# A change to a kernel

A Trainium2 kernel in raw Bass. Each change is traced through the code before it is run; then its result is given, and at the end why.

## The inputs

From the reference program:

~~~python
D_MODEL = 2048
BATCH = 1
SEQ = 256
DEPTH = 1
CHUNK = 64
N_MEM = 256
N_BRANCH = 3
D_CONV = D_MODEL // 2
CONV_WIDTH = 31
ATTN_HEAD_DIM = 64
D_ATTN = D_MODEL // 2
N_ATTN_HEADS = D_ATTN // ATTN_HEAD_DIM
LEFT_CHUNKS = 8
BAND = LEFT_CHUNKS + 1
MAX_REL = 256
N_MEM_HEADS = 4
D_MEM = D_MODEL // 2
MEM_HEAD_DIM = D_MEM // N_MEM_HEADS
D_FF = ((8 * D_MODEL // 3 + 255) // 256) * 256
FFN_CONV_WIDTH = 3
D_IN = 2 * D_CONV + 3 * D_ATTN + D_MEM + N_BRANCH * D_MODEL
SPLITS = (2 * D_CONV, 2 * D_CONV + 3 * D_ATTN, 2 * D_CONV + 3 * D_ATTN + D_MEM)
EPS = 1e-6
NEG_INF = -1e30
HEAD_DIM = 64
N_MIXERS = 4
HEADS_PER_MIXER = 8
GROUP_WIDTH = HEADS_PER_MIXER * HEAD_DIM
MIX_WIDTH = N_MIXERS * GROUP_WIDTH
N_HEADS_TOTAL = N_MIXERS * HEADS_PER_MIXER
SCALE = HEAD_DIM ** -0.5
REL_BUCKETS = 32
REL_MAX_DIST = 2048
DILATED_CONFIGS = ((128, 1), (512, 4), (2048, 16))
SWA_WINDOW = 128
SWA_KV_HEADS = 2
MOBA_BLOCK = 256
MOBA_TOPK = 3
NSA_KV_HEADS = 2
NSA_CMP_BLOCK = 32
def setup_inputs(seed=0):
    out = dict(first_inputs(seed))
    for name, value in second_inputs(seed + 1).items():
        if name != "x":
            out[name + "_2"] = value
    return out
def setup_inputs(seed=0):
    import zlib
    import numpy as np
    out = dict(_drawn_inputs(seed))
    spreads = {}
    factors = {'mem_norm_g': 7.987,
     'gate_b': 2.787,
     'conv_b': 2.804,
     'conv_ln_b': 5.496,
     'rel_bias': 4.691,
     'ffn_conv_b': 2.709,
     'norm1_g_2': 8.0,
     'norm2_g_2': 3.362,
     'nsa_pe_k_2': 8.0,
     'nsa_cmp_w1_k_2': 2.932,
     'nsa_cmp_w2_k_2': 2.779,
     'sinks_2': 64.0,
     'mix_norm_g_2': 8.0,
     'final_g_2': 7.968}
    for name, (base, spread) in spreads.items():
        noise = np.random.default_rng([zlib.crc32(name.encode()), seed]).standard_normal(out[name].shape)
        drawn = base * np.exp(spread * noise) if base else spread * noise
        out[name] = __import__('jax').numpy.asarray(drawn.astype(out[name].dtype))
    for name, factor in factors.items():
        out[name] = (out[name] * factor).astype(out[name].dtype)
    return out
~~~

## The kernel

This version passes the check below. Parts that the changes do not touch are left out, as marked.

~~~python
from contextlib import ExitStack, contextmanager
import numpy as np
import concourse.bass as bass
from concourse import mybir
F32 = mybir.dt.float32
F32R = mybir.dt.float32r
U32 = mybir.dt.uint32
ALU = mybir.AluOpType
ACT = mybir.ActivationFunctionType
AX = mybir.AxisListType
P = 128
S = 256
D = 2048
DC = D // P
HALF = D // 2
HC = HALF // P
TAPS = 31
PAD = TAPS - 1
DFF = 5632
FC = DFF // P
G1 = FC // 4
NE = 16
EPS = 1e-6
NEG = -1e30
NCMP = (S - 32) // 16 + 1
RAW = 2
SPL = 4
AHEAD = SPL - 1
POOLC = 75
PHASES = [("km", HC, "A"), ("vm", HC, "A"), ("qm", HC, "A"), ("q", HC, "A"), ("k", HC, "A"),
# ... lines 31 to 42 left out
OWN = owners()
NT = len(OWN)
BASE = {}
# ... lines 46 to 49 left out
PARAMS = [("mem_norm_g", 16), ("mix_norm_g", 16), ("ffn_norm_g", 16), ("final_norm_g", 16),
# ... lines 51 to 53 left out
PCOL = {}
# ... lines 55 to 58 left out
NPAR = _at
class Tile:
    def __init__(self, k, i=None, n=0, body=None):
        self.k, self.i, self.n, self.body = k, i, n, k if body is None else body
    def __add__(self, m):
        return Tile(self.k + m, self.i, self.n, self.body)
    def plus(self, value, slope):
        return value if self.i is None else value + slope * self.i
    def count(self):
        return self.plus(self.k + 1, self.n)
    def emptied(self, who):
        if self.i is None:
            return OWN[:max(self.k + 1, 0)].count(who)
        each = OWN[self.body:self.body + self.n].count(who)
        if each == 0:
            return OWN[:self.k + 1 + self.n].count(who)
        return OWN[:self.k + 1 + self.n].count(who) - each + each * self.i
class Tally:
    def __init__(self, sem):
        self.sem, self.n, self.i, self.per = sem, 0, None, 0
    def value(self):
        return self.n if self.i is None else self.n + self.per * self.i
    def add(self, ins):
        ins.then_inc(self.sem, 1)
        self.n += 1
        return self.value()
    @contextmanager
    def loop(self, i, per, rounds):
        self.i, self.per, began = i, per, self.n
        yield
        assert self.n - began == per, (self.n - began, per)
        self.i, self.n = None, began + per * rounds
def wait(eng, sem, value):
    if not isinstance(value, int) or value > 0:
        eng.wait_ge(sem, value)
KV_ORDER = [0, 4, 1, 5, 2, 6, 3, 7]
MEM_UNITS = [dict(kind="mem", q=2 * h, k=2 * h, v=2 * h) for h in range(4)]
LOCAL_UNITS = [dict(kind="local", q=h // 2, half=h % 2, k=h // 2, v=h // 2, head=h) for h in range(16)]
def second_units():
# ... lines 98 to 105 left out
    for h in range(8):
        g = KV_ORDER[h]
        base = dict(q=12 + h // 2, half=h % 2, row=24 + g)
        out.append(dict(kind="causal", k=10, v=10, gate=3 * g + 1, part=0, **base))
        out.append(dict(kind="causal", k=11, v=11, gate=3 * g + 2, part=1, **base))
        out.append(dict(kind="cmp", k=None, v=None, gate=3 * g, part=2, **base))
    return out
SECOND_UNITS = second_units()
ALL_UNITS = MEM_UNITS + LOCAL_UNITS + SECOND_UNITS
def bias_dmas(unit):
    return {"mem": 0, "cmp": 0, "local": 4}.get(unit["kind"], 2)
def bias_total(u):
    return sum(bias_dmas(x) for x in ALL_UNITS[u % 2:u + 1:2])
NORMS = [("mem", 16), ("x", 16), ("lnmean", 8), ("lnvar", 8), ("ffn", 16), ("final", 16),
         ("norm1", 16), ("mixa", 4), ("mixb", 4), ("mixc", 4), ("mixd", 4), ("norm2", 16), ("final2", 16)]
NORM_AT = {n: k for k, (n, _) in enumerate(NORMS)}
PRE_AT, _at = {}, 0
for _name, _n in NORMS:
    PRE_AT[_name] = _at
    _at += 0 if _name == "lnmean" else _n
SQ_AT, _at = {}, 0
for _name, _n in NORMS:
    SQ_AT[_name] = _at
    _at += 0 if _name == "lnmean" else _n // 4
SPLITS = [("mem", 16), ("x", 16), ("oa", 8), ("om", 8), ("cv", 8), ("merged", 16), ("ffn", 16),
          ("norm1", 16), ("mixa", 4), ("mixb", 4), ("mixc", 4), ("mixd", 4), ("norm2", 16)]
SPLIT_AT, _at = {}, 0
for _name, _n in SPLITS:
    SPLIT_AT[_name] = (_at, _n)
    _at += _n
def split_end(name):
    return sum(SPLIT_AT[name])
ADA_STEPS = {step: j for j, step in enumerate([0, 2, 3, 5, 6, 8, 9, 11])}
def build(nc, tiles, ada_tiles, x_d, mem_d, params_d, rel_rev, onehot_d, maskrow_d, ident_d,
          cmpmask_d, tab_d, sinks_d, rbias_d, router_d, gd_d, w1_d, w2_d, pe_d, grp_d, out, fbias_d, comb_d):
    with ExitStack() as ctx:
        def sb(name, shape, dt=F32):
            return ctx.enter_context(nc.sbuf_tensor(name, shape, dt))
        def ps(name, shape):
            return ctx.enter_context(nc.psum_tensor(name, shape, F32))
        def sem(name):
            return ctx.enter_context(nc.semaphore(name))
        raw = sb("raw", [P, RAW, 2048])
        w_hi = sb("w_hi", [P, SPL, 2048], F32R)
        w_lo = sb("w_lo", [P, SPL, 2048], F32R)
        a_hi = sb("a_hi", [P, DC, S], F32R)
        a_lo = sb("a_lo", [P, DC, S], F32R)
        h_hi = sb("h_hi", [P, 4, S], F32R)
        h_lo = sb("h_lo", [P, 4, S], F32R)
        pool = sb("pool", [P, POOLC, S])
        par = sb("par", [P, NPAR])
        ones = sb("ones", [P, P])
        ident = sb("ident", [P, P])
        small = sb("small", [P, 724])
        rstd = sb("rstd", [P, S])
        var = sb("var", [P, S])
        mod = sb("mod", [P, 96])
        scale1 = sb("scale1", [P, DC])
        scale2 = sb("scale2", [P, DC])
        cact = sb("cact", [P, DC])
        idx = sb("idx", [P, 8], U32)
        psT = ps("psT", [P, 2, 1024])
        psS = ps("psS", [P, 2, 512])
        psP = ps("psP", [P, 512])
        psO = ps("psO", [P, 512])
        psN = psO[:, 0:S]
        landed = [sem(f"tile_landed{s}") for s in range(RAW)]
        hi_done, lo_done, used = sem("tile_hi_done"), sem("tile_lo_done"), sem("tile_multiplied")
        emptied = {"A": sem("sums_emptied_act"), "D": sem("sums_emptied_dve")}
        L = {n: sem(f"loaded_{n}") for n in
             ("par", "mem", "x", "x_again", "ident", "tables", "sinks", "w1", "cmp", "gd", "router", "comb")}
        names = ["ones_set", "squares_ready", "sums_part", "variance_ready", "std_ready", "normed_ready",
                 "act_hi_ready", "act_lo_ready", "scores_ready", "max_ready", "exp_ready", "recip_ready",
                 "probs_ready", "probs_transposed", "probs_copied", "pv_ready", "head_out", "centered",
                 "conv_in", "conv_done", "dve_step", "merged_ready", "taps_done",
                 "silu_done", "pairs_read", "hidden_hi", "hidden_lo", "ada_used", "ada_added", "ada_scaled", "ada_summed",
                 "ada_sums", "ada_copied", "bias_rows", "bias_rows_copied",
                 "bias_rows_stored", "gd_hi", "gd_lo", "gd_sums", "gd_ready", "cmp_in", "cmp_hidden",
                 "cmp_gelu", "cmp_tanh", "cmp_out", "cmp_ready", "cv_silu", "router_hi",
                 "router_lo", "router_sums", "affinity", "combine", "combine_tr", "combine_copied",
                 "combine_stored", "y_ready", "output_stored", "final_ready", "masks_set", "c_act",
                 "first_out", "mean_sums", "cmp_sums", "cmp_out_used"]
        W = {n: sem(n) for n in names}
        bias_landed = [sem(f"bias_landed{i}") for i in range(2)]
        ada_landed = [sem(f"ada_landed{i}") for i in range(2)]
        def pc(name, j=None, n=1):
            at, width = PCOL[name]
            if j is None:
                return par[:, at:at + width]
            return par[:, at + j:at + j + n] if isinstance(j, int) else par[:, bass.ds(j + at, n)]
        def chunks(a, n):
            return pool[:, a:a + n, :]
        def flat(a, n):
            return pool[:, a:a + n, :].rearrange("p c s -> p (c s)")
        X, MEMX, KM, VM = 0, 16, 32, 40
        QM, Q, CV = 48, 56, 64
        K, V = 16, 24
        SQ = 64
        SQLN = 48
        GLU = 44
        B0, B1, B2 = 0, 16, 32
        H = 32
        ADA, ADACC = 0, 16
        US, YS, HF = 20, 25, 48
        PRE = 0
        Q2, K2, V2, W1, KP = 0, 16, 48, 64, 30
        SC1, SC2 = (0, 8, 12), (60, 28, 68)
        Y, COMB, ES = 0, 16, 52
        GDRAW, RRAW = 60, 60
        slots = flat(CV, 11)[:, 0:(HC + 1) * (S + PAD)].rearrange("p (c s) -> p c s", c=HC + 1)
        hp = slots[:, 1:HC + 1, :]
        cv = slots[:, 0:HC, 0:S]
        def one(name, src, c):
            return cv[:, c, :] if name in ("cv", "lnvar") else pool[:, src + c, :]
        us = flat(US, 5)[:, 0:4 * (S + 2)].rearrange("p (c s) -> p c s", c=4)
        _cols = [0]
        def col(n):
            _cols[0] += n
            return small[:, _cols[0] - n:_cols[0]]
        mx, nmx, den, rden = col(8), col(8), col(8), col(8)
        sinks, esink = col(8), col(8)
        gd = col(48)
        cm_add, cm_mul = col(2 * NCMP), col(2 * NCMP)
        zero = col(1)
        kc_sb = col(NCMP)
        vc_sb = col(P)[0:NCMP, :]
        rb, grp = col(NE), col(NE)
        aff = col(2 * NE)
        w8, m8, gi = col(8), col(8), col(1)
        score, emask, comb = col(NE), col(NE), col(2 * NE)
        iota = col(NE)
        c_x, c_u, c_g = col(2 * NCMP), col(2 * NCMP), col(2 * NCMP)
        def gate_col(part, qt, j):
            return gd[:, 24 * qt + j:24 * qt + j + 1]
        block = ctx.enter_context(nc.Block())
        @block.sync
        def _(sp):
            def load_tile(t):
                wait(sp, lo_done, (t + -RAW).count())
                sp.dma_start(raw[:, t.k % RAW, :], tiles[t.k if t.i is None else t.i * t.n + t.k])\
                    .then_inc(landed[t.k % RAW], 16)
            def toeplitz(dst, dram, base, rows, cols, slot):
                sp.dma_start(dst, bass.AP(dram.tensor, base, [[dram.shape[2] - 1, rows], [1, cols]]))\
                    .then_inc(bias_landed[slot], 16)
# ... lines 250 to 264 left out
            def load_tiles(first, end):
                with sp.Fori(0, (end - first) // 4) as i:
                    for k in range(4):
                        load_tile(Tile(first + k, i, 4))
# ... lines 269 to 285 left out
        def _(act):
            def split(t):
                if t.i is None and t.k >= NT:
                    return
                wait(act, used, (t + -SPL).count())
                act.wait_ge(landed[t.k % RAW], t.plus(16 * (t.k // RAW + 1), 16 * (t.n // RAW)))
                nc.scalar.activation(w_hi[:, t.k % SPL, :], raw[:, t.k % RAW, :], ACT.Copy).then_inc(hi_done, 1)
            def sums(t, n=S):
                act.wait_ge(used, t.count())
                return psT[:, t.k % 2, 0:n]
            def linear(name, n, dest, scale):
                peeled = 4 if name == "km" else 0
                for k in range(peeled):
                    split(Tile(k + AHEAD))
                    nc.scalar.activation(pool[:, dest + k, :], sums(Tile(k)), ACT.Copy, scale=scale)\
                        .then_inc(emptied["A"], 1)
                with act.Fori(0, (n - peeled) // 4) as i:
                    for k in range(4):
                        t = Tile(BASE[name] + peeled + k, i, 4)
                        split(t + AHEAD)
                        nc.scalar.activation(pool[:, bass.ds(i * 4 + (dest + peeled + k), 1), :], sums(t), ACT.Copy,
                                             scale=scale).then_inc(emptied["A"], 1)
            def others(name, n):
                with act.Fori(0, n // 4) as i:
                    for k in range(4):
                        split(Tile(BASE[name] + k, i, 4) + AHEAD)
            def norm(name, src, sq=SQ):
                n = dict(NORMS)[name]
                for g in range(n // 4):
                    at = SQ_AT[name] + g
                    wait(act, W["sums_part"], at - 1)
                    nc.scalar.activation(chunks(sq + 4 * (at % 2), 4), (cv[:, 4 * g:4 * g + 4, :] if name == "lnvar" else chunks(src + 4 * g, 4)),
                                         ACT.Square).then_inc(W["squares_ready"], 1)
                act.wait_ge(W["variance_ready"], NORM_AT[name] + 1)
                nc.scalar.activation(var[:, :], var[:, :], ACT.Sqrt).then_inc(W["std_ready"], 1)
            def hi(name, src, dst, bias=None, pre=None):
                for c in range(SPLIT_AT[name][1]):
                    if pre:
                        act.wait_ge(W["normed_ready"], PRE_AT[pre] + c + 1)
                    nc.scalar.activation(a_hi[:, dst + c, :], one(name, src, c), ACT.Identity,
                                         bias=zero if bias is None else bias[:, c:c + 1])\
                        .then_inc(W["act_hi_ready"], 1)
# ... lines 328 to 362 left out
            act.wait_ge(W["ones_set"], 3)
            norm("mem", MEMX)
            for k in range(AHEAD):
                split(Tile(k))
# ... lines 367 to 369 left out
            act.wait_ge(L["x"], 16)
            norm("x", X)
            act.wait_ge(used, BASE["qm"])
            hi("x", X, 0, pre="x")
# ... lines 374 to 390 left out
                for k in range(12):
                    t = Tile(BASE["gates"] + k, i, 12)
                    split(t + AHEAD)
                    nc.scalar.activation(pool[:, bass.ds(12 * i + k, 1), :], sums(t), ACT.Sigmoid,
                                         bias=pc("gate_b", 12 * i + k)).then_inc(emptied["A"], 1)
            hi("oa", Q, 8)
            hi("om", QM, 0)
            act.wait_ge(W["centered"], 1)
            act.wait_ge(W["act_lo_ready"], split_end("om"))
            norm("lnvar", CV, SQLN)
            others("ya", HC)
            for c in range(HC):
                act.wait_ge(W["normed_ready"], PRE_AT["lnvar"] + c + 1)
                nc.scalar.activation(cv[:, c, :], cv[:, c, :], ACT.Silu,
                                     bias=pc("ln_b", c)).then_inc(W["cv_silu"], 1)
            act.wait_ge(W["cv_silu"], HC)
            act.wait_ge(used, BASE["ym"])
            hi("cv", CV, 8)
            others("ym", HC)
            others("yc", HC)
            act.wait_ge(W["merged_ready"], 2 * HC)
            hi("merged", B1, 0)
            others("wo", DC)
            act.wait_ge(emptied["D"], OWN[:BASE["ffn"]].count("D"))
            norm("ffn", H)
            act.wait_ge(used, BASE["ffn"])
            hi("ffn", PRE, 0, pre="ffn")
            def ada_scale(j, g):
                act.wait_ge(ada_landed[j % 2], 64 * g + 16 * (j // 2 + 1))
                for r in range(2):
                    part = flat(ADA + 8 * (j % 2) + 4 * r, 4)
                    ins = nc.scalar.activation(part, part, ACT.Copy, scale=cact[:, 2 * j + r:2 * j + r + 1])
                ins.then_inc(W["ada_scaled"], 1)
            def ffn_up(t, g, half, row):
                for k in range(4):
                    split(t + k + AHEAD)
                    f = 8 * g + (4 * half + k)
                    if k % 2 == 0:
                        act.wait_ge(W["pairs_read"], 4 * g + (2 * half + k // 2 + 1))
                    src = sums(t + k)
                    nc.scalar.activation(us[:, k, 2:2 + S], src, ACT.Copy)
                    nc.scalar.activation(pool[:, YS + k, :], src, ACT.Identity, scale=row("fconv_w", 2 * 88 + f),
                                         bias=row("fconv_b", f)).then_inc(emptied["A"], 1)
                    if k % 2:
                        act.wait_ge(W["taps_done"], 8 * g + (4 * half + k + 1))
                        nc.scalar.activation(pool[:, YS + k, :], pool[:, YS + k, :], ACT.Silu)\
                            .then_inc(W["silu_done"], 1)
                    if isinstance(g, int):
                        ada_scale(4 * half + k, 0)
                    elif 8 * half + k in ADA_STEPS:
                        ada_scale(ADA_STEPS[8 * half + k], g)
            def expert_up(t, g, half, row):
                for k in range(4):
                    split(t + k + AHEAD)
                    if k % 2 == 0:
                        act.wait_ge(W["pairs_read"], 4 * g + (4 * G1 + 2 * half + k // 2 + 1))
                    nc.scalar.activation(pool[:, ES + k, :], sums(t + k), ACT.Copy if k % 2 else ACT.Silu)\
                        .then_inc(emptied["A"], 1)
            def hidden_hi(t, g, before):
                act.wait_ge(W["pairs_read"], 4 * g + (4 * before + 6))
                act.wait_ge(used, t.count())
                nc.scalar.activation(h_hi[:, :, :], chunks(HF, 4), ACT.Copy).then_inc(W["hidden_hi"], 1)
            def groups(name, up, n, before, ada):
                b = BASE[name]
                for half in range(2):
                    up(Tile(b + 4 * half), 0, half, pc)
                hidden_hi(Tile(b + 7), 0, before)
                with act.Fori(0, n - 1) as i:
                    t = Tile(b + 8, i, 12)
                    up(t, i + 1, 0, pc)
                    for k in range(4):
                        split(t + 4 + k + AHEAD)
                        if ada and 4 + k in ADA_STEPS:
                            ada_scale(ADA_STEPS[4 + k], i + 1)
                    up(t + 8, i + 1, 1, pc)
                    hidden_hi(t + 11, i + 1, before)
                for k in range(4):
                    split(Tile(b + 12 * n - 4 + k) + AHEAD)
                    if ada:
                        ada_scale(2 * k, n)
                        ada_scale(2 * k + 1, n)
            act.wait_ge(L["par"], 16)
            nc.scalar.activation(cact[:, :], pc("c"), ACT.Silu).then_inc(W["c_act"], 1)
            act.wait_ge(W["c_act"], 1)
            groups("ffn", ffn_up, G1, 0, True)
            act.wait_ge(emptied["D"], OWN[:BASE["q2"]].count("D"))
            norm("final", H)
            act.wait_ge(W["normed_ready"], PRE_AT["norm1"])
            norm("norm1", H)
            act.wait_ge(used, BASE["q2"])
            hi("norm1", PRE, 0, bias=mod[:, 0:16], pre="norm1")
            linear("q2", 16, Q2, 1.0 / 8)
            linear("k2", 12, K2, 1.0)
            linear("v2", 8, V2, 1.0)
            act.wait_ge(L["gd"], 16)
            hflat = h_hi[:, :, :].rearrange("p c s -> p (c s)")
            nc.scalar.activation(hflat[:, 0:384], flat(GDRAW, 2)[:, 0:384], ACT.Copy).then_inc(W["gd_hi"], 1)
            for k in range(4):
                t = Tile(BASE["mixed2"] + k)
                split(t + AHEAD)
                nc.scalar.activation(pool[:, V2 + 8 + k, :], sums(t), ACT.Copy).then_inc(emptied["A"], 1)
            act.wait_ge(W["gd_sums"], 1)
            nc.scalar.activation(gd, psO[:, 0:48], ACT.Sigmoid).then_inc(W["gd_ready"], 1)
            for r in range(2):
                act.wait_ge(W["cmp_gelu"], 2 * r + 1)
                nc.scalar.activation(c_u, c_u, ACT.Tanh, scale=float(np.sqrt(2 / np.pi)))\
                    .then_inc(W["cmp_tanh"], 1)
            attend(SECOND_UNITS, 20, SC2)
            act.wait_ge(W["head_out"], 52)
            for m in range(4):
                name = "mix" + "abcd"[m]
                norm(name, Q2 + 4 * m)
                hi(name, Q2 + 4 * m, 4 * m, pre=name)
            others("wout", DC)
            act.wait_ge(emptied["D"], OWN[:BASE["moe"]].count("D"))
            norm("norm2", H)
            act.wait_ge(used, BASE["moe"])
            hi("norm2", PRE, 0, bias=mod[:, 48:64], pre="norm2")
# ... lines 509 to 515 left out
            act.wait_ge(W["first_out"], DC)
            norm("final2", H)
        @block.tensor
        def _(pe):
            def begin(t):
                pe.wait_ge(lo_done, t.count())
                for who in "AD":
                    wait(pe, emptied[who], (t + -2).emptied(who))
            def three(ps_out, w, x_hi, x_lo, k, first, last):
                slot = w.k % SPL
                wh, wl = w_hi[:, slot, k * P:k * P + P], w_lo[:, slot, k * P:k * P + P]
                nc.tensor.matmul(ps_out, wh, x_hi, start=first, stop=False)
                nc.tensor.matmul(ps_out, wh, x_lo, start=False, stop=False)
                return nc.tensor.matmul(ps_out, wl, x_hi, start=False, stop=last)
            def feature_major(t):
                begin(t)
                for k in range(DC):
                    last = three(psT[:, t.k % 2, 0:S], t, a_hi[:, k, :], a_lo[:, k, :], k, k == 0, k == DC - 1)
                last.then_inc(used, 1)
# ... lines 535 to 546 left out
            def half_width(t, a):
                begin(t)
                for n in range(2):
                    for k in range(HC):
                        last = three(psT[:, t.k % 2, n * S:n * S + S], t, a_hi[:, a + k, :], a_lo[:, a + k, :],
                                     HC * n + k, k == 0, k == HC - 1)
                last.then_inc(used, 1)
            def down(t):
                begin(t)
                for n in range(4):
                    for k in range(4):
                        last = three(psT[:, t.k % 2, n * S:n * S + S], t, h_hi[:, k, :], h_lo[:, k, :],
                                     4 * n + k, k == 0, k == 3)
                last.then_inc(used, 1)
            def tiles_of(name, n, multiply, *args):
                peeled = 4 if name in ("km", "ya") else 0
                for k in range(peeled):
                    multiply(Tile(BASE[name] + k), *args)
                with pe.Fori(0, (n - peeled) // 4) as i:
                    for k in range(4):
                        multiply(Tile(BASE[name] + peeled + k, i, 4), *args)
            def norm(name, sq=SQ):
                n = dict(NORMS)[name]
                wait(pe, W["variance_ready"], NORM_AT[name])
                for g in range(n // 4):
                    at = SQ_AT[name] + g
                    pe.wait_ge(W["squares_ready"], at + 1)
                    for c in range(4):
                        last = nc.tensor.matmul(psN, ones[:, :], pool[:, sq + 4 * (at % 2) + c, :],
                                                start=g == 0 and c == 0, stop=g == n // 4 - 1 and c == 3)
                    last.then_inc(W["sums_part"], 1)
            def outs_before(units, u):
                return sum(x.get("part") in (None, 2) for x in units[:u])
            def attend(units, at, scratch, q0, k0, v0, outs):
                n = len(units)
                for u in range(n + 4):
                    if u < n:
                        unit, slot = units[u], (at + u) % 2
                        mem = u >= 2 and units[u - 2]["kind"] == "mem"
                        wait(pe, W["exp_ready"] if mem else W["max_ready"], at + u - 1)
                        for qt in range(2):
# ... lines 588 to 618 left out
                    if u >= 4:
                        v = u - 4
                        unit, slot = units[v], (at + v) % 2
                        pe.wait_ge(W["probs_copied"], at + v + 1)
                        part = unit.get("part")
                        if part in (None, 0):
                            wait(pe, W["head_out"], outs + outs_before(units, v))
                        pT = flat(scratch[1] + 2 * slot, 2)
# ... lines 627 to 634 left out
                        else:
                            vv = pool[:, v0 + unit["v"], :]
                            nc.tensor.matmul(psO[:, 0:S], vv[:, 0:P], pT[:, 0:S], start=part in (None, 0), stop=False)
                            last = nc.tensor.matmul(psO[:, P:S], vv[:, P:S], pT[:, S:S + P], start=False,
                                                    stop=part is None)
                        last.then_inc(W["pv_ready"], 1)
            pe.wait_ge(W["ones_set"], 3)
            norm("mem")
            pe.wait_ge(W["act_lo_ready"], split_end("mem"))
            tiles_of("km", HC, feature_major)
            tiles_of("vm", HC, token_major)
            norm("x")
            pe.wait_ge(W["act_lo_ready"], split_end("x"))
            tiles_of("qm", HC, feature_major)
# ... lines 649 to 661 left out
            for c in range(HC):
                last = nc.tensor.matmul(psN, ones[:, :], cv[:, c, :], start=c == 0, stop=c == HC - 1)
            last.then_inc(W["mean_sums"], 1)
            norm("lnvar", SQLN)
            pe.wait_ge(W["act_lo_ready"], split_end("oa"))
            tiles_of("ya", HC, half_width, 8)
            pe.wait_ge(W["act_lo_ready"], split_end("om"))
            tiles_of("ym", HC, half_width, 0)
            pe.wait_ge(W["act_lo_ready"], split_end("cv"))
            tiles_of("yc", HC, half_width, 8)
            pe.wait_ge(W["act_lo_ready"], split_end("merged"))
            tiles_of("wo", DC, feature_major)
            norm("ffn")
            pe.wait_ge(W["act_lo_ready"], split_end("ffn"))
            def ada_reduce(g):
                pe.wait_ge(W["ada_used"], 8 * g + 8)
                for m in range(8):
                    last = nc.tensor.matmul(psP[:, m:m + 1], flat(ADACC, 4)[:, m * P:m * P + P], ones[:, 0:1],
                                            start=True, stop=True)
                last.then_inc(W["ada_sums"], 1)
            def groups(name, n, before, ada):
                b = BASE[name]
                for k in range(8):
                    feature_major(Tile(b + k))
                with pe.Fori(0, n - 1) as i:
                    t = Tile(b + 8, i, 12)
                    for k in range(4):
                        feature_major(t + k)
                        if ada and k == 0:
                            ada_reduce(i)
                    pe.wait_ge(W["hidden_lo"], i + (before + 1))
                    for k in range(4):
                        down(t + 4 + k)
                    for k in range(4):
                        feature_major(t + 8 + k)
                if ada:
                    ada_reduce(n - 1)
                pe.wait_ge(W["hidden_lo"], before + n)
                for k in range(4):
                    down(Tile(b + 12 * n - 4 + k))
            groups("ffn", G1, 0, True)
            norm("final")
            ada_reduce(G1)
            pe.wait_ge(L["tables"], 48)
            pe.wait_ge(W["ada_copied"], G1 + 1)
            nc.tensor.matmul(psP[0:32, :], flat(Q2, 1)[0:32, 0:32], flat(Q2 + 1, 2)[0:32, :], start=True, stop=True)\
                .then_inc(W["bias_rows"], 1)
            norm("norm1")
            pe.wait_ge(W["act_lo_ready"], split_end("norm1"))
            tiles_of("q2", 16, feature_major)
            tiles_of("k2", 12, feature_major)
            tiles_of("v2", 8, token_major)
            feature_major(Tile(BASE["mixed2"]))
            for k in range(1, 4):
                token_major(Tile(BASE["mixed2"] + k))
            pe.wait_ge(W["gd_lo"], 1)
            hh = h_hi[:, :, :].rearrange("p c s -> p (c s)")
            hl = h_lo[:, :, :].rearrange("p c s -> p (c s)")
            def narrow(n):
                for tt in range(2):
                    for k in range(DC):
                        xh, xl = a_hi[:, k, tt * P:tt * P + P], a_lo[:, k, tt * P:tt * P + P]
                        dst = psO[:, tt * n:tt * n + n]
                        nc.tensor.matmul(dst, xh, hh[:, k * n:k * n + n], start=k == 0, stop=False)
                        nc.tensor.matmul(dst, xh, hl[:, k * n:k * n + n], start=False, stop=False)
                        last = nc.tensor.matmul(dst, xl, hh[:, k * n:k * n + n], start=False, stop=k == DC - 1)
                return last
            pe.wait_ge(W["variance_ready"], NORM_AT["norm1"] + 1)
            narrow(24).then_inc(W["gd_sums"], 1)
            for r in range(2):
                pe.wait_ge(W["cmp_in"], r + 1)
                wait(pe, W["cmp_sums"], r)
                for part in range(2):
                    pe.wait_ge(L["w1"], 32 * (2 * r + part + 1))
                    for j in range(2):
                        for i in range(16):
                            last = nc.tensor.matmul(psS[:, j, 0:NCMP], flat(W1, 8)[64 * j:64 * j + 64, i * P:i * P + P],
                                                    flat(KP, 2)[64 * j:64 * j + 64,
                                                                (16 * part + i) * NCMP:(16 * part + i + 1) * NCMP],
                                                    start=part == 0 and i == 0, stop=part == 1 and i == 15)
                    last.then_inc(W["cmp_hidden"], 1)
                pe.wait_ge(W["cmp_gelu"], 2 * r + 2)
# ... lines 744 to 756 left out
            for m in range(4):
                if m == 0:
                    pe.wait_ge(W["head_out"], 52)
                norm("mix" + "abcd"[m])
            pe.wait_ge(W["act_lo_ready"], split_end("mixd"))
            tiles_of("wout", DC, feature_major)
            norm("norm2")
            pe.wait_ge(W["act_lo_ready"], split_end("norm2"))
            pe.wait_ge(W["router_lo"], 1)
# ... lines 766 to 772 left out
            pe.wait_ge(W["affinity"], 1)
            norm("final2")
        @block.vector
        def _(dve):
            step = Tally(W["dve_step"])
            def link(ins):
                dve.wait_ge(step.sem, step.add(ins))
            def lo(t):
                if t.i is None and t.k >= NT:
                    return
                dve.wait_ge(hi_done, t.count())
                nc.vector.tensor_tensor(w_lo[:, t.k % SPL, :], raw[:, t.k % RAW, :],
                                        w_hi[:, t.k % SPL, :].bitcast(F32), ALU.subtract).then_inc(lo_done, 1)
            def others(name, n):
                with dve.Fori(0, n // 4) as i:
                    for k in range(4):
                        lo(Tile(BASE[name] + k, i, 4) + AHEAD)
            def root(name, width):
                m = NORM_AT[name]
                dve.wait_ge(W["sums_part"], SQ_AT[name] + dict(NORMS)[name] // 4)
                nc.vector.tensor_scalar(var[:, :], psN, 1.0 / width, EPS, ALU.mult, ALU.add)\
                    .then_inc(W["variance_ready"], 1)
                dve.wait_ge(W["std_ready"], m + (1 if m < NORM_AT["lnmean"] else 0))
                link(nc.vector.reciprocal(rstd[:, :], var[:, :]))
            def normed(name, src, dst, gain):
                for c in range(dict(NORMS)[name]):
                    nc.vector.scalar_tensor_tensor(one(name, dst, c), one(name, src, c), gain[:, c:c + 1],
                                                   rstd[:, :], ALU.mult, ALU.mult).then_inc(W["normed_ready"], 1)
            def act_lo(name, src, dst, bias=None):
                for c in range(SPLIT_AT[name][1]):
                    dve.wait_ge(W["act_hi_ready"], SPLIT_AT[name][0] + c + 1)
                    nc.vector.scalar_tensor_tensor(a_lo[:, dst + c, :], one(name, src, c),
                                                   zero if bias is None else bias[:, c:c + 1],
                                                   a_hi[:, dst + c, :].bitcast(F32), ALU.add, ALU.subtract)\
                        .then_inc(W["act_lo_ready"], 1)
            def attend(units, at, scratch, q0):
                n = len(units)
                for u in range(n + 5):
                    if u >= 5:
                        v = u - 5
                        unit = units[v]
                        if unit.get("part") in (None, 2):
                            dve.wait_ge(W["pv_ready"], at + v + 1)
                            if unit["kind"] == "mem":
# ... lines 817 to 903 left out
            with dve.Fori(0, 4) as i:
                with step.loop(i, 2 * TAPS - 2, 4):
                    for k in range(12):
                        lo(Tile(BASE["gates"] + k, i, 12) + AHEAD)
# ... lines 908 to 968 left out
            def ada_copy(g):
                dve.wait_ge(W["ada_sums"], g + 1)
                dst = mod[:, 8 * g:8 * g + 8] if isinstance(g, int) else mod[:, bass.ds(8 * g, 8)]
                nc.vector.tensor_copy(dst, psP[:, 0:8]).then_inc(W["ada_copied"], 1)
            def ffn_up(t, k, g, half):
                f = 8 * g + (4 * half + k)
                dve.wait_ge(emptied["A"], (t + k).emptied("A"))
                y = pool[:, YS + k, :]
                link(nc.vector.scalar_tensor_tensor(y, us[:, k, 1:1 + S], pc("fconv_w", 88 + f), y, ALU.mult, ALU.add))
                nc.vector.scalar_tensor_tensor(y, us[:, k, 0:S], pc("fconv_w", f), y, ALU.mult, ALU.add)\
                    .then_inc(W["taps_done"], 1)
                if k % 2:
                    dve.wait_ge(W["silu_done"], 4 * g + (2 * half + k // 2 + 1))
                    nc.vector.tensor_tensor(pool[:, HF + 2 * half + k // 2, :], y, pool[:, YS + k - 1, :], ALU.mult)\
                        .then_inc(W["pairs_read"], 1)
            def expert_up(t, k, g, half):
                if k % 2:
                    dve.wait_ge(emptied["A"], (t + k).emptied("A"))
                    h = pool[:, HF + 2 * half + k // 2, :]
                    w = pool[:, COMB + g, :] if isinstance(g, int) else pool[:, bass.ds(g + COMB, 1), :]
                    link(nc.vector.tensor_tensor(h, pool[:, ES + k - 1, :], pool[:, ES + k, :], ALU.mult))
                    nc.vector.tensor_tensor(h, h, w, ALU.mult).then_inc(W["pairs_read"], 1)
            def add_down(t, k, acc):
                dve.wait_ge(used, (t + k).count())
                a = flat(acc + 4 * k, 4)
                nc.vector.tensor_tensor(a, psT[:, (t + k).k % 2, :], a, ALU.add).then_inc(emptied["D"], 1)
            def hidden_lo(g):
                dve.wait_ge(W["hidden_hi"], g + 1)
                nc.vector.tensor_tensor(h_lo[:, :, :], chunks(HF, 4), h_hi[:, :, :].bitcast(F32), ALU.subtract)\
                    .then_inc(W["hidden_lo"], 1)
                dve.wait_ge(W["hidden_lo"], g + 1)
            def groups(name, up, n, before, acc, ada, links):
                b = BASE[name]
                for k in range(8):
                    lo(Tile(b + k) + AHEAD)
                    up(Tile(b + 4 * (k // 4)), k % 4, 0, k // 4)
                hidden_lo(before)
                with dve.Fori(0, n - 1) as i:
                    with step.loop(i, links, n - 1):
                        t = Tile(b + 8, i, 12)
                        for k in range(12):
                            lo(t + k + AHEAD)
                            if 4 <= k < 8:
                                add_down(t + 4, k - 4, acc)
                            else:
                                up(t + 4 * (k // 4), k % 4, i + 1, k // 8)
                            if ada and k == 1:
                                ada_copy(i)
                        hidden_lo(i + (before + 1))
                if ada:
                    ada_copy(n - 1)
                for k in range(4):
                    lo(Tile(b + 12 * n - 4 + k) + AHEAD)
                    add_down(Tile(b + 12 * n - 4), k, acc)
            groups("ffn", ffn_up, G1, 0, H, True, 8)
            dve.wait_ge(emptied["D"], OWN[:BASE["q2"]].count("D"))
            root("final", D)
            normed("final", H, H, pc("final_norm_g"))
            ada_copy(G1)
            dve.wait_ge(W["ada_copied"], G1 + 1)
            link(nc.vector.tensor_tensor(mod[:, :], mod[:, :], pc("ada_b"), ALU.add))
            nc.vector.scalar_tensor_tensor(scale1[:, :], mod[:, 16:32], 1.0, pc("norm1_g"), ALU.add, ALU.mult)
            link(nc.vector.scalar_tensor_tensor(scale2[:, :], mod[:, 64:80], 1.0, pc("norm2_g"), ALU.add, ALU.mult))
            dve.wait_ge(W["bias_rows"], 1)
            nc.vector.tensor_tensor(flat(Q2 + 5, 2)[0:32, :], psP[0:32, :], flat(Q2 + 3, 2)[0:32, :], ALU.add)\
                .then_inc(W["bias_rows_copied"], 1)
            root("norm1", D)
            dve.wait_ge(W["bias_rows_stored"], 16)
            normed("norm1", H, PRE, scale1)
            act_lo("norm1", PRE, 0, bias=mod[:, 0:16])
            others("q2", 16)
            others("k2", 12)
            others("v2", 8)
            dve.wait_ge(W["gd_hi"], 1)
            hl = h_lo[:, :, :].rearrange("p c s -> p (c s)")
# ... lines 1044 to 1104 left out
            for tt in range(2):
# ... lines 1106 to 1108 left out
                pairs = [(0, 1), (0, 2), (0, 3), (1, 2), (1, 3), (2, 3)]
                for n, (a, b) in enumerate(pairs):
                    if n == 0:
                        link(nc.vector.tensor_tensor(w8[:, 0:4], by_group[:, a, :], by_group[:, b, :], ALU.add))
# ... lines 1113 to 1148 left out
        def _(pl):
            def attend(units, at, scratch):
                for u, unit in enumerate(units):
                    pl.wait_ge(W["recip_ready"], at + u + 1)
                    for qt in range(2):
                        w = {"mem": S, "cmp": NCMP}.get(unit["kind"], S if qt else P)
                        j = 2 * ((at + u) % 4) + qt
                        p = pool[:, scratch[0] + j, 0:w]
                        last = nc.gpsimd.tensor_scalar(p, p, rden[:, j:j + 1], 1.0, ALU.mult, ALU.mult)
                    last.then_inc(W["probs_ready"], 1)
            pl.dma_start(sinks, sinks_d.partition_broadcast(P)).then_inc(L["sinks"], 16)
            pl.dma_start(rb, rbias_d.partition_broadcast(P)).then_inc(L["sinks"], 16)
            pl.dma_start(grp, grp_d[:, 0:NE]).then_inc(L["sinks"], 16)
            pl.dma_start(iota, grp_d[:, NE:2 * NE]).then_inc(L["sinks"], 16)
            pl.dma_start(cm_add, cmpmask_d[:, 0:2 * NCMP]).then_inc(L["sinks"], 16)
            pl.dma_start(cm_mul, cmpmask_d[:, 2 * NCMP:4 * NCMP]).then_inc(L["sinks"], 16)
            pl.wait_ge(W["act_lo_ready"], split_end("x"))
            for slot in range(2):
                nc.gpsimd.memset(pool[0:64, SC1[2] + 2 * slot, 64:P], NEG)
                ins = nc.gpsimd.memset(pool[0:64, SC1[2] + 1 + 2 * slot, 192:S], NEG)
            ins.then_inc(W["masks_set"], 1)
            attend(MEM_UNITS, 0, SC1)
            attend(LOCAL_UNITS, 4, SC1)
            pl.wait_ge(W["merged_ready"], HC)
            pl.dma_start(chunks(H, DC), x_d).then_inc(L["x_again"], 16)
            pl.wait_ge(W["act_lo_ready"], split_end("merged"))
            pl.dma_start(flat(GDRAW, 2)[:, 0:384], gd_d).then_inc(L["gd"], 16)
            pl.wait_ge(W["act_lo_ready"], split_end("ffn"))
            for s in range(2):
                pl.dma_start(flat(ADA + 8 * s, 8), ada_tiles[s]).then_inc(ada_landed[s], 16)
            added = Tally(W["ada_added"])
            def ada_group(g, loads):
                acc = flat(ADACC, 4)
                for j in range(8):
                    parts = [flat(ADA + 8 * (j % 2) + 4 * r, 4) for r in range(2)]
                    pl.wait_ge(W["ada_scaled"], 8 * g + (j + 1))
                    if j == 0:
                        if not isinstance(g, int) or g > 0:
                            pl.wait_ge(W["ada_sums"], g)
                        ins = nc.gpsimd.tensor_tensor(acc, parts[0], parts[1], ALU.add)
                    else:
                        pl.wait_ge(added.sem, added.add(nc.gpsimd.tensor_tensor(acc, acc, parts[0], ALU.add)))
                        ins = nc.gpsimd.tensor_tensor(acc, acc, parts[1], ALU.add)
                    ins.then_inc(W["ada_used"], 1)
                    pl.wait_ge(W["ada_used"], 8 * g + (j + 1))
                    if j + 2 < 8 or loads:
                        pl.dma_start(flat(ADA + 8 * (j % 2), 8), ada_tiles[8 * g + (j + 2)])\
                            .then_inc(ada_landed[j % 2], 16)
            ada_group(0, True)
            with pl.Fori(0, G1 - 1) as i:
                with added.loop(i, 7, G1 - 1):
                    ada_group(i + 1, True)
            ada_group(G1, False)
            pl.wait_ge(W["ada_used"], 8 * (G1 + 1))
            pl.dma_start(flat(Q2, 1)[0:32, 0:32], tab_d).then_inc(L["tables"], 16)
            pl.dma_start(flat(Q2 + 1, 2)[0:32, :], onehot_d).then_inc(L["tables"], 16)
            pl.dma_start(flat(Q2 + 3, 2)[0:32, :], maskrow_d).then_inc(L["tables"], 16)
            pl.wait_ge(W["hidden_lo"], G1)
            pl.dma_start(flat(28, 1)[:, 0:64], w2_d[0]).then_inc(L["cmp"], 16)
            pl.dma_start(flat(28, 1)[:, 64:P], w2_d[0]).then_inc(L["cmp"], 16)
            pl.dma_start(flat(28, 1)[:, P:P + 64], w2_d[1]).then_inc(L["cmp"], 16)
            for j in range(2):
                pl.dma_start(flat(29, 1)[64 * j:64 * j + 64, 0:64], pe_d).then_inc(L["cmp"], 16)
            pl.wait_ge(W["bias_rows_copied"], 1)
            pl.dma_start(fbias_d, flat(Q2 + 5, 2)[0:32, :].unsqueeze(1).to_broadcast([32, P, 512])).then_inc(W["bias_rows_stored"], 16)
            pl.wait_ge(W["bias_rows_stored"], 16)
            pl.wait_ge(W["act_lo_ready"], split_end("norm1"))
            for n in range(4):
                wait(pl, W["cmp_hidden"], n)
                for j in range(2):
                    pl.dma_start(flat(W1, 8)[64 * j:64 * j + 64, :], w1_d[n]).then_inc(L["w1"], 16)
            attend(SECOND_UNITS, 20, SC2)
            pl.wait_ge(W["head_out"], 52)
            pl.dma_start(flat(RRAW, 1)[:, 0:256], router_d).then_inc(L["router"], 16)
            pl.wait_ge(W["act_lo_ready"], split_end("norm2"))
            nc.gpsimd.memset(chunks(Y, DC), 0.0).then_inc(W["y_ready"], 1)
# ... lines 1225 to 1229 left out
SMALL_LOADS = 6
INPUTS = ["tiles", "ada_tiles", "x", "mem", "params", "rel_rev", "onehot", "maskrow", "ident", "cmpmask",
          "tab", "sinks", "rbias", "router", "gd", "w1", "w2", "pe", "grp"]
def bucket(dist):
    dist = np.maximum(dist, 0)
    large = 16 + (np.log(np.maximum(dist, 1).astype(np.float32) / np.float32(16))
                  / np.float32(np.log(2048 / 16)) * np.float32(16)).astype(np.int32)
    return np.where(dist < 16, dist, np.minimum(large, 31))
def constants():
# ... lines 1239 to 1248 left out
    grp = np.tile(np.concatenate([np.arange(NE) // 4, np.arange(NE)]), (P, 1))
    return dict(onehot=onehot, maskrow=maskrow, ident=np.eye(P, dtype=np.float32),
                cmpmask=cmpmask.astype(np.float32), grp=grp.astype(np.float32))
def layout(a):
    def chunk_cols(v):
        return v.reshape(-1, P).T
    def fm(x):
        return np.ascontiguousarray(x.T.reshape(-1, P, x.shape[0]).transpose(1, 0, 2))
    def cut(w, kc, nc_):
        k, n = w.shape
        t = w.reshape(k // (kc * P), kc, P, n // (nc_ * P), nc_, P)
        return t.transpose(3, 0, 2, 4, 1, 5).reshape(-1, P, 2048)
    def down(w):
        k, n = w.shape
        t = w.reshape(k // 512, 4, P, n // 512, 4, P)
        return t.transpose(0, 3, 2, 4, 1, 5).reshape(-1, P, 2048)
    def pairs(a_, b_):
        return np.stack([a_, b_], axis=1).reshape(-1, P, 2048)
    def grouped(up, dn):
        n = len(dn) // 4
        up, dn = up.reshape(n, 8, P, 2048), dn.reshape(n, 4, P, 2048)
        parts = [up[0]]
        for g in range(1, n):
            parts += [up[g, 0:4], dn[g - 1], up[g, 4:8]]
        return parts + [dn[n - 1]]
    a = {k: np.asarray(v) for k, v in a.items()}
    w_in = a["w_in"][0]
# ... lines 1276 to 1280 left out
    o = np.cumsum([0, 512, 512, 512, 512, 128, 128, 512, 512, 512, 512, 128, 128, 128, 128, 128, 128, 24])
    part = [two[:, o[n]:o[n + 1]] for n in range(17)]
    def heads(w):
        return w.reshape(D, 8, 64)[:, KV_ORDER].reshape(D, 512)
    def rows(w):
        w = w.reshape(4, 8, 64, -1).copy()
        for m in (1, 3):
            w[m] = w[m][KV_ORDER]
        return w.reshape(D, -1)
    second = np.concatenate([part[0], heads(part[3]), part[6], heads(part[9]), part[1], part[7], part[4], part[10],
                             part[12], part[14], part[2], part[8], part[11], part[5], part[13], part[15]], axis=1)
    eg, eu, ed = a["exp_w_gate_2"][0], a["exp_w_up_2"][0], a["exp_w_down_2"][0]
    experts = np.concatenate([pairs(cut(eg[e], 16, 1), cut(eu[e], 16, 1)) for e in range(NE)])
# ... lines 1294 to 1300 left out
    assert out["tiles"].shape == (NT, P, 2048)
    ada = a["ada_w_2"][0].reshape(8, 2, P, 12, 1024)
    out["ada_tiles"] = ada.transpose(3, 0, 2, 1, 4).reshape(96, P, 2048)
    out["x"], out["mem"] = fm(a["x"][0]), fm(a["mem"][0])
    by_name = dict(
# ... lines 1306 to 1312 left out
    out["rel_rev"] = np.tile(a["rel_bias"][0][:, None, ::-1], (1, 64, 1))
# ... lines 1314 to 1316 left out
    out["router"] = a["router_w_2"].reshape(DC, P, NE).transpose(1, 0, 2).reshape(P, -1)
    out["gd"] = part[16].reshape(DC, P, 24).transpose(1, 0, 2).reshape(P, -1)
    def w1(w):
        return w[0].reshape(2, 16, 64, P).transpose(0, 2, 1, 3).reshape(2, 64, 2048)
# ... lines 1321 to 1325 left out
def kernel(**inputs):
# ... lines 1327 to 1331 left out
    for name in INPUTS:
        arrays[name + "_dram"] = np.ascontiguousarray(laid[name])
        args.append(nc.dram_tensor(name + "_dram", laid[name].shape, F32, kind="ExternalInput").ap())
    out = nc.dram_tensor("out_dram", (P, DC, S), F32, kind="ExternalOutput").ap()
    fbias = nc.dram_tensor("bias_rows_dram", (32, P, 512), F32, kind="Internal").ap()
    comb = nc.dram_tensor("combine_dram", (NE, S), F32, kind="Internal").ap()
# ... lines 1338 to 1342 left out
~~~

## The check

Each version is built for the chip and then run in the instruction-level simulator with its race detector on. The run must end, and the outputs must be finite and agree with the reference within bounds. A version can fail by a data race, a semaphore race, a deadlock, NaN or inf, wrong values, a read of memory that it has not written, or a refusal by the build. The simulator fills memory that was never written with NaN and refuses most reads of bytes that still belong to an earlier tile.

## Change 1, to the kernel above

~~~diff
--- before.py
+++ after.py
@@ -135,7 +135,7 @@
     _at += _n
 def split_end(name):
     return sum(SPLIT_AT[name])
-ADA_STEPS = {step: j for j, step in enumerate([0, 2, 3, 5, 6, 8, 9, 11])}
+ADA_STEPS = {step: j for j, step in enumerate([1, 2, 4, 5, 6, 8, 9, 10])}
 def build(nc, tiles, ada_tiles, x_d, mem_d, params_d, rel_rev, onehot_d, maskrow_d, ident_d,
           cmpmask_d, tab_d, sinks_d, rbias_d, router_d, gd_d, w1_d, w2_d, pe_d, grp_d, out, fbias_d, comb_d):
     with ExitStack() as ctx:
@@ -187,7 +187,7 @@
                  "first_out", "mean_sums", "cmp_sums", "cmp_out_used"]
         W = {n: sem(n) for n in names}
         bias_landed = [sem(f"bias_landed{i}") for i in range(2)]
-        ada_landed = [sem(f"ada_landed{i}") for i in range(2)]
+        ada_landed = [sem(f"ada_landed{i}") for i in range(4)]
         def pc(name, j=None, n=1):
             at, width = PCOL[name]
             if j is None:
@@ -205,7 +205,7 @@
         GLU = 44
         B0, B1, B2 = 0, 16, 32
         H = 32
-        ADA, ADACC = 0, 16
+        ADA, ADACC = (0, 8, 52, 62), 16
         US, YS, HF = 20, 25, 48
         PRE = 0
         Q2, K2, V2, W1, KP = 0, 16, 48, 64, 30
@@ -416,9 +416,9 @@
             act.wait_ge(used, BASE["ffn"])
             hi("ffn", PRE, 0, pre="ffn")
             def ada_scale(j, g):
-                act.wait_ge(ada_landed[j % 2], 64 * g + 16 * (j // 2 + 1))
+                act.wait_ge(ada_landed[j % 4], 32 * g + 16 * (j // 4 + 1))
                 for r in range(2):
-                    part = flat(ADA + 8 * (j % 2) + 4 * r, 4)
+                    part = flat(ADA[j % 4] + 4 * r, 4)
                     ins = nc.scalar.activation(part, part, ACT.Copy, scale=cact[:, 2 * j + r:2 * j + r + 1])
                 ins.then_inc(W["ada_scaled"], 1)
             def ffn_up(t, g, half, row):
@@ -474,7 +474,7 @@
             act.wait_ge(W["c_act"], 1)
             groups("ffn", ffn_up, G1, 0, True)
             act.wait_ge(emptied["D"], OWN[:BASE["q2"]].count("D"))
-            norm("final", H)
+            norm("final", H, US)
             act.wait_ge(W["normed_ready"], PRE_AT["norm1"])
             norm("norm1", H)
             act.wait_ge(used, BASE["q2"])
@@ -687,7 +687,7 @@
                     t = Tile(b + 8, i, 12)
                     for k in range(4):
                         feature_major(t + k)
-                        if ada and k == 0:
+                        if ada and k == 1:
                             ada_reduce(i)
                     pe.wait_ge(W["hidden_lo"], i + (before + 1))
                     for k in range(4):
@@ -700,7 +700,7 @@
                 for k in range(4):
                     down(Tile(b + 12 * n - 4 + k))
             groups("ffn", G1, 0, True)
-            norm("final")
+            norm("final", US)
             ada_reduce(G1)
             pe.wait_ge(L["tables"], 48)
             pe.wait_ge(W["ada_copied"], G1 + 1)
@@ -1012,7 +1012,7 @@
                                 add_down(t + 4, k - 4, acc)
                             else:
                                 up(t + 4 * (k // 4), k % 4, i + 1, k // 8)
-                            if ada and k == 1:
+                            if ada and k == 2:
                                 ada_copy(i)
                         hidden_lo(i + (before + 1))
                 if ada:
@@ -1174,13 +1174,13 @@
             pl.wait_ge(W["act_lo_ready"], split_end("merged"))
             pl.dma_start(flat(GDRAW, 2)[:, 0:384], gd_d).then_inc(L["gd"], 16)
             pl.wait_ge(W["act_lo_ready"], split_end("ffn"))
-            for s in range(2):
-                pl.dma_start(flat(ADA + 8 * s, 8), ada_tiles[s]).then_inc(ada_landed[s], 16)
+            for s in range(4):
+                pl.dma_start(flat(ADA[s], 8), ada_tiles[s]).then_inc(ada_landed[s], 16)
             added = Tally(W["ada_added"])
             def ada_group(g, loads):
                 acc = flat(ADACC, 4)
                 for j in range(8):
-                    parts = [flat(ADA + 8 * (j % 2) + 4 * r, 4) for r in range(2)]
+                    parts = [flat(ADA[j % 4] + 4 * r, 4) for r in range(2)]
                     pl.wait_ge(W["ada_scaled"], 8 * g + (j + 1))
                     if j == 0:
                         if not isinstance(g, int) or g > 0:
@@ -1191,9 +1191,9 @@
                         ins = nc.gpsimd.tensor_tensor(acc, acc, parts[1], ALU.add)
                     ins.then_inc(W["ada_used"], 1)
                     pl.wait_ge(W["ada_used"], 8 * g + (j + 1))
-                    if j + 2 < 8 or loads:
-                        pl.dma_start(flat(ADA + 8 * (j % 2), 8), ada_tiles[8 * g + (j + 2)])\
-                            .then_inc(ada_landed[j % 2], 16)
+                    if j + 4 < 8 or loads:
+                        pl.dma_start(flat(ADA[j % 4], 8), ada_tiles[8 * g + (j + 4)])\
+                            .then_inc(ada_landed[j % 4], 16)
             ada_group(0, True)
             with pl.Fori(0, G1 - 1) as i:
                 with added.loop(i, 7, G1 - 1):
~~~

### Trace

1. Hunks in order.
 - `ADA_STEPS` becomes `[1, 2, 4, 5, 6, 8, 9, 10]`: moves the ScalarE scale steps inside each loop trip.
 - `ada_landed`: 2 semaphores become 4.
 - `ADA` becomes pool chunks 0-7, 8-15, 52-59, 62-69; `ADACC` stays 16-19.
 - `ada_scale`: slot `j % 4`, wait `32 * g + 16 * (j // 4 + 1)`.
 - ScalarE and TensorE `norm("final")`: squares move from `SQ` (64-71) to `US` (20-27).
 - `ada_reduce(i)` moves from after k == 0 to after k == 1; `ada_copy(i)` from k == 1 to k == 2.
 - GpSimd: four initial loads, `parts` from `ADA[j % 4]`, refill of tile `8 * g + j + 4`.

2. Does `ADA_STEPS` still cover all eight j? Steps 0-3 and 8-11 come from `8 * half + k`, steps 4-7 from `4 + k`. Steps 1, 2 give j 0, 1; steps 4, 5, 6 give j 2, 3, 4; steps 8, 9, 10 give j 5, 6, 7. Eight scales per trip, in ascending j. Group 0 uses `ada_scale(4 * half + k, 0)`, and group 11 uses the trailing `2 * k` and `2 * k + 1`. The counts agree with `8 * g + (j + 1)`.

3. Landing counts. Each slot takes two tiles per group, so 32 per group. Group 0: j=0 waits 16, j=4 waits 32. Group 5: 176 and 192. Group 11: 368 and 384, that is 24 loads of 16 on each slot, 96 tiles in all. The last group loads only for j 0-3, tiles 92-95. Each refill follows `pl.wait_ge(W["ada_used"], 8 * g + (j + 1))`, so one DMA per slot semaphore is in flight. Exact.

4. Can the moved steps deadlock? In trip i, scales j 0-3 of group i+1 need refills issued after `ada_used` of group i, j 4-7. Those scales were done in the previous trip. Scale j=4 at step 6 needs GpSimd's j=0 add, which waits `ada_sums >= i+1`. TensorE gives that after tile k=1, once `ada_used` reaches `8 * i + 8`. Tile k=1 needs only ScalarE's earlier emptying. In the tail, `ada_reduce(n - 1)` precedes the last down tiles, and ScalarE's k=1 split needs only the first of them. No cycle.

5. Is psP kept until `ada_copy(i)` has read it? The next `ada_reduce(i+1)` follows tile k=1 of trip i+1, whose `begin` waits `lo_done`. That tile's `lo` is issued by VectorE at k=10 of trip i, after the copy at k=2. The Trainium skill gives VectorE as a strict FIFO, and the `lo` increment comes later on that queue. The copy itself waits `ada_sums`, so its read follows the matmuls. Closed.

6. Are the new slots free at the first load? The loads follow `act_lo_ready` at `split_end("ffn")`. That stands behind the ffn normalisation, whose squares in 64-71 TensorE had already summed. `HF` is 48-51, `H` is 32-47, and `GDRAW` occupies 60-61, exactly between 52-59 and 62-69. No overlap within the ffn phase. The older owners of 52-59 and 62-69 (`Q`, `cv`) were consumed for splits before "merged".

7. Squares of "final" in 20-27 overlap `US` 20-24 and `YS` 25-28. Their last readers are VectorE's `ffn_up` steps. ScalarE first executes `act.wait_ge(emptied["D"], OWN[:BASE["q2"]].count("D"))`, met by the last `add_down`, after those steps on VectorE. The `w2` loads touch chunk 28 and beyond, so 20-27 stay clear of them. `ADACC` ends at 19. TensorE reads the same base through `norm("final", US)`. Closed.

8. `norm("norm1", H)` keeps the default `sq=SQ`, which is 64-71, while ADA slot 3 is 62-69. Who last touches slot 3? Group 11, j=7 (7 % 4 = 3): ScalarE scales it in place, then GpSimd adds `parts[0]` (62-65) and `parts[1]` (66-69) into `acc`. Does anything order those two GpSimd reads before ScalarE's first norm1 squares?
 `SQ_AT`: mem 0, x 4, lnvar 8, ffn 10, final 14, norm1 18. For g=0, at=18 writes 64-67 after `sums_part >= 17`; for g=1, at=19 writes 68-71 after `sums_part >= 18`. Both values come from the "final" sums. The additional wait is `normed_ready >= PRE_AT["norm1"]` = 16+16+8+16+16 = 72, met by the last `normed("final")`.

9. Tracing back from `normed_ready` 72: VectorE runs `ada_copy(n - 1)`, the last `add_down`, `root("final")`, `normed("final")`, and only afterwards `ada_copy(G1)`. The `ada_copy(10)` waits `ada_sums >= 11`, hence `ada_used >= 88`: groups 0 to 10 only. TensorE runs `norm("final", US)` before `ada_reduce(G1)`, so `sums_part` 17 and 18 precede its wait for `ada_used >= 96`. Only at=20 (`sums_part >= 19`) and at=21 lie behind that wait, and by then 64-71 have been written.

10. Could another wait give the order? ScalarE's `ada_scale(7, 11)` waits `ada_landed[3] >= 384`. That refill followed GpSimd's j=3 use, so j=3 is ordered, but j=7 comes after the scale it answers. ScalarE's remaining waits are `emptied["D"]`, `variance_ready` for final, `sums_part` and `normed_ready`. None descends from GpSimd's `ada_used` 96. ScalarE and GpSimd are independent queues, ordered only through semaphores. Therefore the reads of 64-65 by the `parts[0]` add and 66-69 by the `parts[1]` add are unordered against the Square writes to 64-67 and 68-71.

11. Was this overlap present before? With `ADA = 0` the slots were 0-15, apart from 64-71, so the conflict is new. The diff moves only "final" off `SQ`. Later `w1` loads into 64-71 and `V2` writes into 48-59 come after norm1's splits, which follow `ada_copy(G1)` through VectorE and hence `ada_used` 96. Those are ordered.

12. Weighing: counts, progress, the psP hand-over and the slot choice hold up. The fault is the norm1 squares over ADA slot 3. In time, the whole final normalisation would normally pass between the last scale and those squares, so the values may well survive. The accesses nevertheless have no ordering chain on any schedule. Left-out lines belong to other phases and cannot add a wait between the printed ScalarE lines. The forecast is a data race reported between GpSimd's last adds and ScalarE's squares.

Verdict before the run: it fails with a data race (chance of passing: 8 in 100).

### Result

The version failed with a data race.

~~~text
RaceCondition: Single-core race (core 0)
WRITE(pool) without proper synchronization with prior op READ(pool) which is Pool instruction #332, but this WRITE is only synchronized with Pool instructions through #324.
Prior Instruction I-16099 :  PL TensorTensor wait:S[ada_scaled]>=96 out=[dt.float32@pool_set+4096:[[19200, 128], [1, 1024]]] in=[dt.float32@pool_set+4096:[[19200, 128], [1, 1024]], dt.float32@pool_set+15872:[[19200, 128], [1, 1024]]] op=AluOpType.add  update:S[ada_added]++1
Current Instruction I-2064 : ACT Activation wait:S[sums_part]>=17 out=[dt.float32@pool_set+16384:[[19200, 128], [1, 1024]]] in=[dt.float32@pool_set+8192:[[19200, 128], [1, 1024]], 0, 1, 0] func=ActivationFunctionType.Square  update:S[squares_ready]++1
~~~

## Trying a fix

Steps 8 to 10 found this fault: I-2064 waits `sums_part` >= 17 and squares into 64-67, while Pool #332 still reads 62-65 (slot 3) after `ada_scaled` 96. A repair must order or separate them; moving both `norm1` ends to `US` adds no wait and covers 66-71 too.

~~~diff
--- before.py
+++ after.py
@@ -477,5 +477,5 @@
             norm("final", H, US)
             act.wait_ge(W["normed_ready"], PRE_AT["norm1"])
-            norm("norm1", H)
+            norm("norm1", H, US)
             act.wait_ge(used, BASE["q2"])
             hi("norm1", PRE, 0, bias=mod[:, 0:16], pre="norm1")
@@ -707,5 +707,5 @@
             nc.tensor.matmul(psP[0:32, :], flat(Q2, 1)[0:32, 0:32], flat(Q2 + 1, 2)[0:32, :], start=True, stop=True)\
                 .then_inc(W["bias_rows"], 1)
-            norm("norm1")
+            norm("norm1", US)
             pe.wait_ge(W["act_lo_ready"], split_end("norm1"))
             tiles_of("q2", 16, feature_major)
~~~

Squares of norm1 now use 20-27, clear of all four slots, of `ADACC` 16-19, of the tables and bias rows in 0-6 and of chunks 28-29. The parity hand-over from final continues: at=18 follows `sums_part` 17. `K2` takes 16-27 only after q2, behind TensorE's sums. The w1 loads into 64-71 follow `ada_used` 96 on GpSimd itself. The remaining risk is another fault hidden by the first, perhaps in left-out lines; it seems small. Chance of passing: 90 in 100.

The patched version passed the check.

The run confirms that the patched version as a whole is race-free in the simulator with correct values; it was not run on a chip. The patch cures the fault by separating the chunks, adds no order and gives up no part of the change. The four slots, the shifted scale steps and the later `ada_reduce` were tested only together, so none of them is proven alone. The check reported no other fault.

## Why change 1 failed

The deciding rule, from the Trainium skill's page "Trainium Architecture — The Big Picture", is that engines run independently and synchronise only through semaphores. Before the change no such chain was needed here, because the weight slots and the norm1 squares shared no chunk. A chip would be exposed to the failing version too: a late GpSimd add would read squares instead of scaled weights. Not run on a chip.

The trace in hindsight. The forecast before the run was right, by the real cause. Steps 8 to 10 decided it: the chunk overlap, the squares' place in the sequence and the missing path from `ada_used` 96. The second pair named, `parts[1]` (66-69), is likewise unordered but is not in the message; the patched version has neither.

Step 6 has one false detail: "The older owners of 52-59 and 62-69 (`Q`, `cv`)". Chunks 52-55 belonged to `QM` (48-55), and `Q` begins at 56. The conclusion stands, since `om` is split before "merged", and the lnvar squares put into 52-55 after it (`SQLN`) are summed before it too. Step 4's "needs only ScalarE's earlier emptying" leaves out the `lo_done` wait in `begin`; that tile's split and `lo` come three tiles earlier, so there is still no cycle.

The patched version keeps the other hunks and passed, so under the simulator the combination shows no fault in counts, progress, the psP hand-over or the "final" squares in `US`.

To carry over. When a buffer is given new chunks of a shared pool, list every other user of those chunks, including those that reach them through a default argument. For each later user that writes them, find what orders its first write after the buffer's last access, here GpSimd's adds from slot 3 in the last group; between two engines that is a chain of semaphores. Where there is none, add the order or give one of the two other chunks.
